# Moving the hi/lo weight split of the QKV-phase slabs from GpSimd to ScalarE plus an accumulating DMA

A Trainium2 kernel in raw Bass, reviewed for correctness before it was run.

## The reference

~~~python
import math
import jax, jax.numpy as jnp
from jax import lax
import numpy as np
D_MODEL = 1024
BATCH = 1
SEQ = 512
DEPTH = 2
N_META = 16
C_CONV = D_MODEL
CONV_K = 31
HEAD_DIM = 64
N_HEADS = D_MODEL // (2 * HEAD_DIM)
V_DIM = 2 * HEAD_DIM
Q_W = N_HEADS * 2 * HEAD_DIM
K_W = N_HEADS * 2 * HEAD_DIM
V_W = N_HEADS * V_DIM
GATE_W = 2 * D_MODEL
N_IN = 2 * C_CONV + Q_W + K_W + V_W + GATE_W
SPLITS = (2 * C_CONV, 2 * C_CONV + Q_W, 2 * C_CONV + Q_W + K_W, 2 * C_CONV + Q_W + K_W + V_W)
D_FF = 4 * D_MODEL
ROPE_THETA = 10000.0
BLOCK_Q = 128
NORM_EPS = 1e-6
SUBLN_EPS = 1e-5
kernel_name = 'hybrid_conformer_conv_diff_attn_gated'
def rms_norm(t, g, eps=NORM_EPS):
    t32 = t.astype(jnp.float32)
    y = t32 * lax.rsqrt(jnp.mean(t32 * t32, axis=-1, keepdims=True) + eps)
    return (y * g.astype(jnp.float32)).astype(t.dtype)
def layer_norm(t, g, b, eps=NORM_EPS):
    t32 = t.astype(jnp.float32)
    mu = jnp.mean(t32, axis=-1, keepdims=True)
    var = jnp.mean(jnp.square(t32 - mu), axis=-1, keepdims=True)
    y = (t32 - mu) * lax.rsqrt(var + eps)
    return (y * g.astype(jnp.float32) + b.astype(jnp.float32)).astype(t.dtype)
def rope_tables(n_pos, dim):
    inv = 1.0 / (ROPE_THETA ** (jnp.arange(0, dim, 2, dtype=jnp.float32) / dim))
    ang = jnp.arange(n_pos, dtype=jnp.float32)[:, None] * inv[None, :]
    return jnp.cos(ang), jnp.sin(ang)
def apply_rope(t, cos, sin):
    c = cos[None, :, None, None, :]
    s = sin[None, :, None, None, :]
    t32 = t.astype(jnp.float32)
    t1, t2 = jnp.split(t32, 2, axis=-1)
    return jnp.concatenate([t1 * c - t2 * s, t2 * c + t1 * s], axis=-1).astype(t.dtype)
def causal_depthwise_conv(a, w, b):
    y = lax.conv_general_dilated(a, w.reshape(CONV_K, 1, C_CONV).astype(a.dtype), window_strides=(1,),
                                 padding=[(CONV_K - 1, 0)], dimension_numbers=('NWC', 'WIO', 'NWC'),
                                 feature_group_count=C_CONV)
    return y + b
def diff_attention(q, k, v, lam):
    L = q.shape[1]
    scale = HEAD_DIM ** -0.5
    outs = []
    for i in range(L // BLOCK_Q):
        kend = (i + 1) * BLOCK_Q
        qs = q[:, i * BLOCK_Q:kend]
        ks = k[:, :kend]
        vs = v[:, :kend]
        s = jnp.einsum('bqhcd,bkhcd->bchqk', qs, ks).astype(jnp.float32) * scale
        q_pos = i * BLOCK_Q + jnp.arange(BLOCK_Q)
        k_pos = jnp.arange(kend)
        mask = k_pos[None, :] <= q_pos[:, None]
        s = jnp.where(mask, s, -jnp.inf)
        p = jax.nn.softmax(s, axis=-1)
        a = p[:, 0] - lam * p[:, 1]
        outs.append(jnp.einsum('bhqk,bkhe->bqhe', a.astype(vs.dtype), vs))
    return jnp.concatenate(outs, axis=1)
def setup_inputs(seed: int = 0) -> dict:
    key = jax.random.key(seed)
    ks = jax.random.split(key, 20)
    f32 = jnp.float32
    nrm = lambda k, shape, s: jax.random.normal(k, shape, f32) * s
    return {
        'x': nrm(ks[0], (BATCH, SEQ, D_MODEL), 1.0),
        'meta_tokens': nrm(ks[1], (N_META, D_MODEL), 1.0),
        'norm_mix': 1.0 + nrm(ks[2], (DEPTH, D_MODEL), 0.02),
        'w_in': nrm(ks[3], (DEPTH, D_MODEL, N_IN), D_MODEL ** -0.5),
        'b_glu': nrm(ks[4], (DEPTH, 2 * C_CONV), 0.02),
        'conv_w': nrm(ks[5], (DEPTH, CONV_K, C_CONV), CONV_K ** -0.5),
        'conv_b': nrm(ks[6], (DEPTH, C_CONV), 0.02),
        'conv_ln_g': 1.0 + nrm(ks[7], (DEPTH, C_CONV), 0.02),
        'conv_ln_b': nrm(ks[8], (DEPTH, C_CONV), 0.02),
        'w_pw': nrm(ks[9], (DEPTH, C_CONV, D_MODEL), C_CONV ** -0.5),
        'b_pw': nrm(ks[10], (DEPTH, D_MODEL), 0.02),
        'q_norm': 1.0 + nrm(ks[11], (DEPTH, HEAD_DIM), 0.02),
        'k_norm': 1.0 + nrm(ks[12], (DEPTH, HEAD_DIM), 0.02),
        'lambdas': nrm(ks[13], (DEPTH, 4, HEAD_DIM), 0.1),
        'subln': 1.0 + nrm(ks[14], (DEPTH, V_DIM), 0.02),
        'w_o': nrm(ks[15], (DEPTH, D_MODEL, D_MODEL), D_MODEL ** -0.5),
        'norm_mlp': 1.0 + nrm(ks[16], (DEPTH, D_MODEL), 0.02),
        'w_up': nrm(ks[17], (DEPTH, D_MODEL, D_FF), D_MODEL ** -0.5),
        'w_down': nrm(ks[18], (DEPTH, D_FF, D_MODEL), 0.5 * D_FF ** -0.5),
    }
def reference(x, meta_tokens, norm_mix, w_in, b_glu, conv_w, conv_b, conv_ln_g, conv_ln_b, w_pw, b_pw,
              q_norm, k_norm, lambdas, subln, w_o, norm_mlp, w_up, w_down):
    B, S, D = x.shape
    L = S + N_META
    Lp = -(-L // BLOCK_Q) * BLOCK_Q
    meta = jnp.broadcast_to(meta_tokens[None].astype(x.dtype), (B, N_META, D))
    h = jnp.concatenate([meta, x, jnp.zeros((B, Lp - L, D), x.dtype)], axis=1)
    cos, sin = rope_tables(Lp, HEAD_DIM)
    for l in range(DEPTH):
        lam_init = 0.8 - 0.6 * math.exp(-0.3 * l)
        u = rms_norm(h, norm_mix[l])
        proj = u @ w_in[l]
        glu_in, q, k, v, gates = jnp.split(proj, SPLITS, axis=-1)
        a = glu_in + b_glu[l]
        a = a[..., :C_CONV] * jax.nn.sigmoid(a[..., C_CONV:])
        a = causal_depthwise_conv(a, conv_w[l], conv_b[l])
        a = jax.nn.silu(layer_norm(a, conv_ln_g[l], conv_ln_b[l]))
        y_conv = a @ w_pw[l] + b_pw[l]
        q = apply_rope(rms_norm(q.reshape(B, Lp, N_HEADS, 2, HEAD_DIM), q_norm[l]), cos, sin)
        k = apply_rope(rms_norm(k.reshape(B, Lp, N_HEADS, 2, HEAD_DIM), k_norm[l]), cos, sin)
        v = v.reshape(B, Lp, N_HEADS, V_DIM)
        lp = lambdas[l].astype(jnp.float32)
        lam = jnp.exp(jnp.sum(lp[0] * lp[1])) - jnp.exp(jnp.sum(lp[2] * lp[3])) + lam_init
        o = diff_attention(q, k, v, lam)
        o = rms_norm(o, subln[l], SUBLN_EPS) * (1.0 - lam_init)
        y_attn = o.reshape(B, Lp, D)
        g_conv, g_attn = jnp.split(gates, 2, axis=-1)
        merged = jax.nn.sigmoid(g_conv) * y_conv + jax.nn.sigmoid(g_attn) * y_attn
        h = h + merged @ w_o[l]
        u = rms_norm(h, norm_mlp[l])
        h = h + jnp.square(jax.nn.relu(u @ w_up[l])) @ w_down[l]
    return h[:, N_META:N_META + S]
_drawn_inputs = setup_inputs
def setup_inputs(seed=0):
    import zlib
    import numpy as np
    out = dict(_drawn_inputs(seed))
    spreads = {}
    factors = {'norm_mix': 2.897,
     'b_glu': 5.955,
     'conv_b': 3.32,
     'conv_ln_g': 5.775,
     'conv_ln_b': 6.531,
     'b_pw': 3.861,
     'q_norm': 5.998,
     'k_norm': 7.381,
     'subln': 5.524,
     'norm_mlp': 3.897}
    for name, (base, spread) in spreads.items():
        noise = np.random.default_rng([zlib.crc32(name.encode()), seed]).standard_normal(out[name].shape)
        drawn = base * np.exp(spread * noise) if base else spread * noise
        out[name] = __import__('jax').numpy.asarray(drawn.astype(out[name].dtype))
    for name, factor in factors.items():
        out[name] = (out[name] * factor).astype(out[name].dtype)
    return out
~~~

## The kernel before

This version passed the check below.

Parts that the change does not touch are left out, as marked.

~~~python
import math
from contextlib import ExitStack
import numpy as np
import concourse.bass as bass
from concourse import mybir
ACT = mybir.ActivationFunctionType
ALU = mybir.AluOpType
AX_X = mybir.AxisListType.X
F32 = mybir.dt.float32
F32R = mybir.dt.float32r
BF16 = mybir.dt.bfloat16
I32 = mybir.dt.int32
ds = bass.ds
P = 128
LAYERS = 2
D = 1024
NT = D // P
SEQ = 512
META = 16
T = META + SEQ
TAPS = 31
PAD = TAPS - 1
HEADS = 8
HD = 64
NORM_EPS = 1e-6
SUBLN_EPS = 1e-5
SCALE = HD ** -0.5
MASKED = -1e30
ROPE_THETA = 10000.0
TOK = [(0, META)] + [(META + P * i, P) for i in range(SEQ // P)]
NTOK = len(TOK)
SLAB = NT * 2 * P
N_GLU, N_QKV, N_GATE, N_PW, N_O, N_MLP = 8, 12, 8, 4, 4, 32
S_QKV = N_GLU
S_GATE = S_QKV + N_QKV
S_PW = S_GATE + N_GATE
S_O = S_PW + N_PW
S_MLP = S_O + N_O
SLABS = S_MLP + N_MLP
MLP_ORDER = [("up", 0), ("up", 1), ("down", 0), ("up", 2), ("down", 1), ("up", 3), ("down", 2), ("down", 3)]
A_GLU, A_GATE, A_PW, A_O, A_MLP = 0, 16, 32, 40, 48
A_TILES = A_MLP + 64
V_NMIX, V_NMLP, V_BA, V_BG, V_CB, V_LNG, V_LNB, V_BPW, V_SUB, V_CW = 0, 8, 16, 24, 32, 40, 48, 56, 64, 65
V_N = V_CW + NT * TAPS
R_COS, R_SIN, R_QN, R_KN, R_LAM = 0, NTOK * HD, 2 * NTOK * HD, 2 * NTOK * HD + HD, 2 * NTOK * HD + 2 * HD
R_N = R_LAM + 4 * HD
WIDTH = [META + P * i for i in range(NTOK)]
E_OFF = [1344, 1200, 928, 528, 0]
E_N = 1360
S_AT = {4: (0, 0), 3: (1, 0), 2: (2, 0), 1: (2, 272), 0: (2, 432)}
S_TAIL = (2, 416)
FRONT = 512
GROUPS = [[2, 1, 0, "tail"], [4], [3]]
EARLY = 11
EARLY_TILES = 6
LATE = [(ch, k) for ch in range(NT) for k in range(EARLY if ch < EARLY_TILES else 0, TAPS)]
HEAD_TAPS = range(PAD - META + 1, TAPS)
BLOCK = {(4, 1): 0, (4, 2): 1, (4, 3): 2, (4, 4): 3, (3, 1): 4, (3, 2): 5, (3, 3): 6, (1, 1): 7,
         (2, 1): 8, (2, 2): 9, (0, 0): 10, (1, 0): 11, (2, 0): 12, (3, 0): 13, (4, 0): 14}
ROUNDS = [[(4, 1), (4, 2), (4, 3), (4, 4)], [(3, 1), (3, 2), (3, 3), (1, 1)], [(2, 1), (2, 2), (0, 0)],
# ... lines 61 to 102 left out
EARLY_GATES = 8
# ... lines 104 to 144 left out
ROUND = transpose_rounds()
def build(nc, x_t, w_slabs, pvecs, rows_in, ident_in, mask_in, identb_in, out, h_spill):
    ctx = ExitStack()
    with ctx:
        sem = lambda name: ctx.enter_context(nc.semaphore(name))
# ... lines 150 to 156 left out
        ROW = T * 4
        r_a, r_u, r_x, r_o = region(NT * ROW), region(2 * NT * ROW), region(NT * (T + PAD) * 4), region(NT * ROW)
        r_p, r_w = region(4 * NT * ROW), region(6 * SLAB * 4)
        h = at("h", [P, NT, T], F32, r_a)
        conv = at("conv", [P, NT, T], F32, r_a)
# ... lines 162 to 171 left out
        tap = at("tap", [P, NT, META], F32, r_o + 6 * ROW)
        relu = at("relu", [P, 2, T], F32, r_o)
        relu2 = at("relu2", [P, T], F32, r_o + 2 * ROW)
        c = r_p
        tabs = at("tabs", [P, 2, 2, NTOK, HD], F32, c); c += 4 * NTOK * HD * 4
        rtmp = at("rtmp", [P, NTOK, 2 * P], F32, c); c += NTOK * 2 * P * 4
        raw = at("raw", [P, 2, NTOK, 2 * P], F32, c); c += 2 * NTOK * 2 * P * 4
        assert EARLY_GATES * ROW <= c - r_p
        qk = at("qk", [P, 2, 2, 2, T], F32R, c); c += 8 * ROW
        v_sb = at("v_sb", [P, 2, NTOK, 2 * P], F32, c); c += 2 * NTOK * 2 * P * 4
        e = at("e", [P, 2, E_N], F32, c); c += 2 * E_N * 4
        a_t = at("a_t", [P, 15, P], F32, c); c += 15 * P * 4
        es_eps = at("es_eps", [P, 2, 8], F32, c); c += 2 * 8 * 4
        q_new = at("q_new", [P, 4 * NTOK], F32, c); c += -(-4 * NTOK * 4 // 32) * 32
        squares = at("squares", [P, 4, HD], F32, c); c += 4 * HD * 4
        assert c <= r_w
        sg = at("sg", [P, 2 * NT, T], F32, r_p)
        cact = at("cact", [P, 2, NT, T], F32R, r_p + 2 * NT * ROW)
        ln_sum, ln_mean, ln_rs, ln_t = (at(x, [P, T], F32, r_x + k * ROW) for k, x in enumerate(["ln_sum", "ln_mean", "ln_rs", "ln_t"]))
        g_tmp = at("g_tmp", [P, 2, T], F32, r_x + 4 * ROW)
        m_tmp = at("m_tmp", [P, 2, T], F32, r_x + 6 * ROW)
        u2 = at("u2", [P, 2, NT, T], F32R, r_p)
        hid_b = at("hid_b", [P, 2, NT, T], F32R, r_p + 2 * NT * ROW)
        hid = [u, hid_b]
        w_raw = at("w_raw", [P, 2, SLAB], F32, r_w)
        w_hi = at("w_hi", [P, 2, SLAB], F32R, r_w + 2 * SLAB * 4)
        w_lo = at("w_lo", [P, 2, SLAB], F32R, r_w + 4 * SLAB * 4)
        def small(name, shape, dt=F32):
            n = int(np.prod(shape[1:])) * (2 if dt == BF16 else 4)
            return at(name, shape, dt, region(n))
        r_inv = small("r_inv", [P, T])
        y = small("y", [P, NTOK, P])
        r_inv2 = small("r_inv2", [P, T])
        pvec = small("pvec", [P, V_N])
        ident = small("ident", [P, P])
        ones = small("ones", [P, P])
        maskb = small("maskb", [P, P], BF16)
        identb = small("identb", [P, P], BF16)
        tick = small("tick", [P, 1])
        lam = small("lam", [P, 4])
        sub_g = small("sub_g", [P, 1])
        ms_t = small("ms_t", [P, 8])
        rs_t = small("rs_t", [P, 8])
        eps_t = small("eps_t", [P, 8])
        ssq = small("ssq", [P, 2, 4 * NTOK])
        q_scale = small("q_scale", [P, NTOK, 4])
        nw_a = small("nw_a", [P, 20])
        nw_v = small("nw_v", [P, 20])
        nw_y = small("nw_y", [P, 20])
        mx = small("mx", [P, 2, 6])
        nb = small("nb", [P, 2, 6])
        es = small("es", [P, 2, 6])
        er = small("er", [P, 2, 6])
        osq = small("osq", [P, 6])
        assert base <= nc.sbuf_usable_end, (base, nc.sbuf_usable_end)
        psum = ctx.enter_context(nc.psum_tensor("psum", [P, 8, 512], F32))
        S_BANK, T_BANK, CONV_BANK = 2, 5, 7
        ST_BANK = (4, 7)
        SUM_BANK, SUM_COL = 6, 304
        in_landed = sem("in_landed")
        h_landed = [sem(f"h_landed{k}") for k in range(4)]
        pv_landed, rows_landed = sem("pv_landed"), sem("rows_landed")
        w_landed = [sem("w_landed0"), sem("w_landed1")]
        spilled, reloaded, stored = sem("spilled"), sem("reloaded"), sem("stored")
        w_ready, w_used = sem("w_ready"), sem("w_used")
        a_full, b_full, s_full, t_full = (sem(x) for x in ("a_full", "b_full", "s_full", "t_full"))
        st_full = sem("st_full")
        a_free, b_free, t_free = ([sem(f"{x}{k}") for k in range(2)] for x in ("a_free", "b_free", "t_free"))
        const_ready = sem("const_ready")
        h_new = sem("h_new")
        u_hi, u_ready = sem("u_hi"), sem("u_ready")
        ms_ready, sqrt_ready = sem("ms_ready"), sem("sqrt_ready")
        ln_ready = sem("ln_ready")
        glu_sig, glu_out = sem("glu_sig"), sem("glu_out")
        conv_head, centred, squared, sq_used = (sem(x) for x in ("conv_head", "centred", "squared", "sq_used"))
        var_ready, dev_ready = sem("var_ready"), sem("dev_ready")
        silu_in, silu_hi, cact_ready = sem("silu_in"), sem("silu_hi"), sem("cact_ready")
        roped, raw_clear, turned = sem("roped"), sem("raw_clear"), sem("turned")
        qk_hi = sem("qk_hi")
        max_ready, exp_done, p_ready = sem("max_ready"), sem("exp_done"), sem("p_ready")
        o_sq = sem("o_sq")
        lam_in, lam_exp = sem("lam_in"), sem("lam_exp")
        gate_out = sem("gate_out")
        m_in, m_hi, m_ready = sem("m_in"), sem("m_hi"), sem("m_ready")
        hid_hi, hid_ready = sem("hid_hi"), sem("hid_ready")
        v_chain, a_chain, p_chain = sem("v_chain"), sem("a_chain"), sem("p_chain")
        block = ctx.enter_context(nc.Block())
        def mid4(ap, n):
            return ap.rearrange("p t (o d) -> p t o d", o=1).to_broadcast([P, ap.shape[1], n, ap.shape[2]])
        def a_ps(layer, slot, full=False):
            lo, n, k = (0, T, 2) if full else span(layer)
            return psum[:, 2 * slot:2 * slot + k, 0:n // k]
        def row(ap, layer, full=False):
# ... lines 265 to 292 left out
        def conv_tap(layer, first, ch, k, begins, ends):
            w = pvec[:, ds(first * TAPS + (V_CW + ch * TAPS + k), 1)]
            x = xg[:, ds(first + ch, 1), META + k:k + T]
            done = conv[:, ds(first + ch, 1), META:T]
            acc = psum[:, CONV_BANK:CONV_BANK + 1, 0:SEQ]
            if k == 0:
                return nc.vector.tensor_scalar(acc, x, w, pvec[:, ds(first + (V_CB + ch), 1)], ALU.mult, ALU.add)
            return nc.vector.scalar_tensor_tensor(out=done if ends else acc, in0=x, scalar=w, in1=done if begins else acc, op0=ALU.mult, op1=ALU.add)
        def late_taps(chain, layer):
            for ch, k in LATE:
# ... lines 303 to 305 left out
        def _(sp):
            n = LAYERS * SLABS // 2
            slabs = w_slabs.rearrange("(i b) p c -> b i p c", b=2)
            for k, landed in enumerate(h_landed):
                if k == 1:
                    sp.dma_start(w_raw[:, 0, :], slabs[0, 0]).then_inc(w_landed[0], 16)
                sp.dma_start(h[:, 2 * k:2 * k + 2, :], x_t[:, 2 * k:2 * k + 2, :]).then_inc(landed, 16)
            for dst, src in ((ident, ident_in), (maskb, mask_in), (identb, identb_in)):
                sp.dma_start(dst[:], src).then_inc(in_landed, 16)
            sp.dma_start(w_raw[:, 1, :], slabs[1, 0]).then_inc(w_landed[1], 16)
            with sp.Fori(1, n) as i:
                for b in range(2):
                    sp.wait_ge(w_ready, 2 * i + (b - 1))
                    sp.dma_start(w_raw[:, b, :], slabs[b, ds(i, 1)].rearrange("o p c -> p (o c)")).then_inc(w_landed[b], 16)
            for i in range(NT):
                sp.wait_ge(h_new, (LAYERS - 1) * NT + i + 1)
                sp.dma_start(out[:, i, :], h[:, i, META:T]).then_inc(stored, 16)
            sp.wait_ge(stored, 16 * NT)
        @block.gpsimd
        def _(pool):
            chain = Count(pool, p_chain)
            def split(b, nth, first=False):
                pool.wait_ge(w_landed[b], 16 * nth + 16)
                if not first:
                    pool.wait_ge(w_used, 2 * nth + (b - 1))
                nc.gpsimd.tensor_tensor(tick[:], ones[:, 0:1], ones[:, 0:1], ALU.mult)
                chain.link(nc.gpsimd.tensor_scalar(w_hi[:, b, :], w_raw[:, b, :], 1.0, 1.0, ALU.mult, ALU.mult))
                for c in range(0, SLAB, SLAB // 4):
                    last = nc.gpsimd.tensor_tensor(w_lo[:, b, c:c + SLAB // 4], w_raw[:, b, c:c + SLAB // 4], w_hi[:, b, c:c + SLAB // 4], ALU.subtract)
                last.then_inc(w_ready, 1)
            def splits(first, last):
                with pool.Fori(0, last - first) as i:
                    chain.enter(i, 2)
                    for b in range(2):
                        split(b, i + first)
                chain.leave(last - first)
            def head_taps(layer):
                if 0 not in q_tiles(layer):
                    return
                pool.wait_ge(glu_out, (layer + 1) * NT)
                taps = pvec[:, V_CW:V_CW + NT * TAPS].rearrange("p (c k) -> p c k", k=TAPS)
                bias = pvec[:, V_CB:V_CB + NT].rearrange("p (c o) -> p c o", o=1)
                acc = conv[:, :, 0:META]
                for k in HEAD_TAPS:
                    w, x = taps[:, :, k:k + 1].to_broadcast([P, NT, META]), xg[:, :, k:k + META]
                    if k == HEAD_TAPS[0]:
                        chain.link(nc.gpsimd.tensor_tensor(acc, x, w, ALU.mult))
                        chain.link(nc.gpsimd.tensor_tensor(acc, acc, bias.to_broadcast([P, NT, META]), ALU.add))
                    else:
                        chain.link(nc.gpsimd.tensor_tensor(tap[:], x, w, ALU.mult))
                        ins = nc.gpsimd.tensor_tensor(acc, acc, tap[:], ALU.add)
                        if k == TAPS - 1:
                            announce(pool, ins, conv_head, 1)
                        else:
                            chain.link(ins)
                    yield
            def turn(layer, pair, x):
                b_read_wait(pool, b_before(layer, pair) + b_of(layer, "qk"[x]))
                nth = (layer * 4 + pair) * 2 + x
                if nth:
                    pool.wait_ge(roped, nth)
                x4 = raw[:, x].rearrange("p t (g d) -> p t g d", d=HD)
                t4 = rtmp[:].rearrange("p t (g d) -> p t g d", d=HD)
                H2 = HD // 2
                nc.gpsimd.tensor_tensor(t4[:, :, :, 0:H2], x4[:, :, :, H2:HD], mid4(tabs[:, x, 1, :, 0:H2], 4), ALU.mult)
                nc.gpsimd.tensor_tensor(t4[:, :, :, H2:HD], x4[:, :, :, 0:H2], mid4(tabs[:, x, 1, :, H2:HD], 4), ALU.mult).then_inc(turned, 1)
            pool.wait_ge(const_ready, 1)
            for b in range(2):
                split(b, 0, first=True)
            done = 1
            for layer in range(LAYERS):
                s0 = layer * SLABS + S_QKV
                splits(done, s0 // 2)
                split(0, s0 // 2)
                split(1, s0 // 2)
                taps = head_taps(layer)
                for s in range(s0 + 2, s0 + N_QKV + 2):
                    pair, x = (s - 2 - s0) // 3, (s - 2 - s0) % 3 - 1
                    for _ in range(2):
                        next(taps, None)
                    if x >= 0:
                        turn(layer, pair, x)
                    split(s % 2, s // 2)
                for _ in taps:
                    pass
                done = (s0 + N_QKV + 2) // 2
            splits(done, LAYERS * SLABS // 2)
        @block.tensor
        def _(pe):
            def a_tile(layer, slot, b, col, src, full=False, waits=None, blocks=range(NT)):
                lo, n, k = (0, T, 2) if full else span(layer)
                n //= k
                for kc in blocks:
                    if waits:
                        pe.wait_ge(waits[0], waits[1] + kc + 1)
                    cut = slice(kc * 2 * P + col * P, kc * 2 * P + col * P + P)
                    for m, (w, part) in enumerate([(w_hi, 0), (w_hi, 1), (w_lo, 0)]):
                        for j in range(k):
                            at0 = lo + j * n
                            last = nc.tensor.matmul(psum[:, 2 * slot + j, 0:n], w[:, b, cut], src[:, part, kc, at0:at0 + n],
                                                    start=(kc == 0 and m == 0), stop=(kc == NT - 1 and m == 2))
                return last
            def a_slabs(layer, slab, tile, n_turns, src, ready, full=False, hook=None):
                s0, n0 = layer * SLABS + slab, layer * A_TILES + tile
                def body(i, hook=None):
                    for b in range(2):
                        pe.wait_ge(w_ready, i * 2 + (s0 + b + 1))
                        for col in range(2):
                            third = full and isinstance(i, int) and b == 1 and col == 0
                            if (n0 or b or not isinstance(i, int)) and not third:
# ... lines 416 to 426 left out
            def partition_sums(layer, ready, value, src, full=False, cols=False):
# ... lines 428 to 430 left out
                for j in range(k):
                    last = nc.tensor.matmul(psum[:, SUM_BANK + j if full else ST_BANK[j], 0:n], ones[:], src[:, lo + j * n:lo + j * n + n], start=True, stop=True)
                if cols:
                    for t, (t0, tn) in enumerate(TOK):
                        last = nc.tensor.matmul(psum[0:tn, SUM_BANK, SUM_COL + 2 * t:SUM_COL + 2 * t + 2], src[:, t0:t0 + tn], ones[:, 0:2], start=True, stop=True)
                last.then_inc(st_full, 1)
            def b_tile(layer, n, b, t, half):
# ... lines 438 to 440 left out
                for kc in range(NT) if half is None else range(half * NT // 2, (half + 1) * NT // 2):
                    for m, (part, w) in enumerate([(0, w_hi), (1, w_hi), (0, w_lo)]):
                        last = nc.tensor.matmul(psum[0:tn, n % 2, 0:2 * P], u[:, part, kc, t0:t0 + tn], w[:, b, kc * 2 * P:(kc + 1) * 2 * P],
                                                start=(kc == 0 and m == 0), stop=(kc == NT - 1 and m == 2))
# ... lines 445 to 451 left out
            def scores(layer, hh, c):
                done = (layer * HEADS + hh) * 2 + c
                round_wait(pe, ROUND["k", layer, hh // 2, hh % 2])
                rows64 = slice(HD * c, HD * c + HD)
# ... lines 456 to 463 left out
                for n, group in enumerate(GROUPS):
                    if done:
                        pe.wait_ge(exp_done, 3 * (done - 1) + n + 1)
                    for i in group:
                        if i == "tail":
# ... lines 469 to 521 left out
            def early_gate(layer, k, part):
                slab, n = layer * SLABS + S_GATE + k // 2, layer * A_TILES + A_GATE + k
                if part == 0:
                    if k % 2 == 0:
                        pe.wait_ge(w_ready, slab + 1)
                    if k:
                        pe.wait_ge(a_free[(k - 1) % 2], (n - 1) // 2 + 1)
# ... lines 529 to 535 left out
            for layer in range(LAYERS):
# ... lines 537 to 540 left out
                for stage in range(5):
                    tiles, n = b_tiles(layer), b_before(layer, stage)
                    for step, x, *c in schedule(layer, stage):
                        if step == "tile":
                            what, t = tiles[x]
                            slab = layer * SLABS + S_QKV + 3 * stage + "vqk".index(what)
                            pe.wait_ge(w_ready, slab + 1)
                            b_tile(layer, n + x, slab % 2, t, c[0])
                        elif step == "gate":
# ... lines 550 to 579 left out
        def _(act):
            chain = Count(act, a_chain)
            link = chain.link
            def norm_tile(i, k, par, layer, gain, dst, full=False):
# ... lines 584 to 586 left out
                nc.scalar.activation(sq[:, par, lo:lo + n],
                                     h[:, ds(i, 1), lo:lo + n].rearrange("p o n -> p (o n)"), ACT.Square)
                nc.scalar.mul(dst[:, 0, ds(i, 1), lo:lo + n].rearrange("p o n -> p (o n)"),
                              h[:, ds(i, 1), lo:lo + n].rearrange("p o n -> p (o n)"), pvec[:, ds(gain + i, 1)]).then_inc(u_hi, 1)
            def b_evict(layer, pair, j, what, t):
                n = b_before(layer, pair) + j
                tn = TOK[t][1]
                s = layer * SLABS + S_QKV + 3 * pair + "vqk".index(what)
                if t == NTOK - 1:
                    act.wait_ge(w_used, s + 1)
                else:
                    act.wait_ge(b_full, n + 1 - (layer * N_QKV + 3 * pair + "vqk".index(what)))
                if what == "v":
                    if pair == 0 and t == 0:
                        act.wait_ge(raw_clear, layer + 1)
                    if t == 0 and (layer or pair > 1):
                        before = ("pv", layer, 2 * pair - 3) if pair > 1 else ("pv", layer - 1, HEADS - 1)
                        act.wait_ge(t_full, ROUND[before] + 1)
                        if pair > 1 and 0 in q_tiles(layer):
                            act.wait_ge(t_full, ROUND["o0", layer, 2 * pair - 3] + 1)
                    nc.scalar.mul(v_sb[0:tn, pair % 2, t, :], psum[0:tn, n % 2, 0:2 * P], rs_t[0:tn, t:t + 1]).then_inc(b_free[n % 2], 1)
                else:
                    x = "qk".index(what)
                    if pair:
                        act.wait_ge(t_full, ROUND["k", layer, pair - 1, 1] + 1)
                    nc.scalar.copy(raw[0:tn, x, t, :], psum[0:tn, n % 2, 0:2 * P])
                    act.wait_ge(b_free[(n - 1) % 2], (n - 1) // 2 + 1)
                    for g in range(4):
                        last = nc.scalar.activation(squares[0:tn, g, :], psum[0:tn, n % 2, g * HD:(g + 1) * HD], ACT.Square, accum_out=ssq[0:tn, x, 4 * t + g:4 * t + g + 1])
                    last.then_inc(b_free[n % 2], 1)
            def exps(layer, hh, c):
                g = (layer * HEADS + hh) * 2 + c
                act.wait_ge(max_ready, 2 * g + 1)
                if c == 0 and hh:
                    act.wait_ge(t_full, ROUND["p", layer, hh - 1, 3] + 1)
                x = hh % 2 * 2 + c
                for group in GROUPS:
                    if group == [3]:
                        act.wait_ge(max_ready, 2 * g + 2)
                    for i in group:
                        if i == "tail":
                            bank, at0 = S_TAIL
                            ins = nc.scalar.activation(e[:, c, E_OFF[4] + FRONT:E_OFF[4] + T], psum[:, S_BANK + bank, at0:at0 + T - FRONT], ACT.Exp,
                                                       bias=nb[:, c, 4:5], scale=q_scale[:, 4, x:x + 1], accum_out=es[:, c, 5:6])
                        elif i in q_tiles(layer):
                            tn, w = TOK[i][1], min(WIDTH[i], FRONT)
                            bank, at0 = S_AT[i]
                            ins = nc.scalar.activation(e[0:tn, c, E_OFF[i]:E_OFF[i] + w], psum[0:tn, S_BANK + bank, at0:at0 + w], ACT.Exp,
                                                       bias=nb[0:tn, c, i:i + 1], scale=q_scale[0:tn, i, x:x + 1], accum_out=es[0:tn, c, i:i + 1])
                    ins.then_inc(exp_done, 1)
            def at_evict(layer, hh, half):
                g = layer * HEADS + hh
                if g:
                    act.wait_ge(t_full, ROUND[last_pv(layer, hh)] + 1)
                    if 0 in q_tiles(layer) and hh:
                        act.wait_ge(t_full, ROUND["o0", layer, hh - 1] + 1)
                for r in (2 * half, 2 * half + 1):
                    n = ROUND["p", layer, hh, r]
                    act.wait_ge(t_full, n + 1)
                    k, kn = (2 if r == 2 else 4), (META if r == 3 else P)
                    b0 = BLOCK[ROUNDS[r][0]]
                    last = nc.scalar.copy(a_t[0:kn, b0:b0 + k, :], psum[0:kn, T_BANK + n % 2, 0:k * P].rearrange("p (a b) -> p a b", a=k))
                    if r == 2 and 0 in q_tiles(layer):
                        last = nc.scalar.copy(a_t[0:META, BLOCK[0, 0], 0:META], psum[0:META, T_BANK + n % 2, 2 * P:2 * P + META])
                    last.then_inc(t_free[n % 2], 1)
            def o_squares(layer, hh):
# ... lines 653 to 658 left out
                if 0 in q_tiles(layer):
                    n = ROUND["o0", layer, hh]
                    act.wait_ge(t_full, n + 1)
                    link(nc.scalar.activation(y[0:META, 0, :], psum[0:META, T_BANK + n % 2, 0:P], ACT.Square, accum_out=osq[0:META, 0:1]))
                    nc.scalar.copy(y[0:META, 0, :], psum[0:META, T_BANK + n % 2, 0:P]).then_inc(t_free[n % 2], 1)
                for i in range(1, NTOK):
                    last = nc.scalar.activation(y[:, i, :], psum[:, T_BANK + pv % 2, (i - 1) * P:i * P], ACT.Square, accum_out=osq[:, i:i + 1])
                last.then_inc(o_sq, 1)
            def y_evict(layer, hh):
# ... lines 668 to 670 left out
                act.wait_ge(t_full, n + 1)
                nc.scalar.mul(o_t[:, hh, META:T], psum[:, T_BANK + n % 2, :], sub_g[:, 0:1]).then_inc(t_free[n % 2], 1)
                if 0 in q_tiles(layer):
                    n = ROUND["y0", layer, hh]
                    act.wait_ge(t_full, n + 1)
                    nc.scalar.mul(o_t[:, hh, 0:META], psum[:, T_BANK + n % 2, 0:META], sub_g[:, 0:1]).then_inc(t_free[n % 2], 1)
            def qk_evict(layer, pair, name, head):
                x = "qk".index(name)
                if head == 0:
                    n = ROUND["meta", layer, pair]
                    act.wait_ge(t_full, n + 1)
                    x0 = 0 if 0 in q_tiles(layer) else 1
                    nc.scalar.copy(qk[:, x0:2, :, 0, 0:META], psum[:, T_BANK + n % 2, 2 * x0 * META:4 * META].rearrange("p (x h m) -> p x h m", x=2 - x0, h=2)).then_inc(qk_hi, 1)
                for hh in range(2) if head is None else [head]:
                    n = ROUND[name, layer, pair, hh]
                    act.wait_ge(t_full, n + 1)
                    nc.scalar.copy(qk[:, x, hh, 0, META:T], psum[:, T_BANK + n % 2, :]).then_inc(qk_hi, 1)
            act.wait_ge(const_ready, 1)
            for layer in range(LAYERS):
# ... lines 690 to 734 left out
                for i in range(NT):
                    act.wait_ge(silu_in, layer * NT + i + 1)
                    link(nc.scalar.activation(conv[:, i, lo:lo + n], conv[:, i, lo:lo + n], ACT.Silu,
                                              bias=pvec[:, V_LNB + i:V_LNB + i + 1], scale=pvec[:, V_LNG + i:V_LNG + i + 1]))
                    nc.scalar.copy(cact[:, 0, i, lo:lo + n], conv[:, i, lo:lo + n]).then_inc(silu_hi, 1)
                gate_sigmoid(EARLY_GATES + 4, 2 * NT)
                act.wait_ge(cact_ready, (layer + 1) * NT)
                act.dma_start(h[:], h_spill if layer else x_t).then_inc(reloaded, 16)
                with act.Fori(0, NT // 2) as i:
                    for j in range(2):
                        act.wait_ge(m_in, i * 2 + (layer * NT + j + 1))
                        nc.scalar.copy(u[:, 0, ds(i * 2 + j, 1), lo:lo + n].rearrange("p o n -> p (o n)"), m_tmp[:, j, lo:lo + n]).then_inc(m_hi, 1)
                k0 = (layer * 2 + 1) * NT
                with act.Fori(0, NT // 2) as i:
# ... lines 749 to 776 left out
        def _(dve):
            chain = Count(dve, v_chain)
            link = chain.link
            V = nc.vector
            def norm_tile(i, k, par, layer, gain, dst, full=False):
                lo, n, _ = (0, T, 2) if full else span(layer)
                dve.wait_ge(u_hi, k + 1)
                link(V.tensor_tensor(sumsq[:, lo:lo + n], sumsq[:, lo:lo + n], sq[:, par, lo:lo + n], ALU.add))
                announce(dve, V.scalar_tensor_tensor(out=dst[:, 1, ds(i, 1), lo:lo + n], in0=h[:, ds(i, 1), lo:lo + n],
                                              scalar=pvec[:, ds(gain + i, 1)], in1=dst[:, 0, ds(i, 1), lo:lo + n],
                                              op0=ALU.mult, op1=ALU.subtract), u_ready, k + 1)
            def newton(y_, v_, t_):
                link(V.tensor_tensor(t_, y_, y_, ALU.mult))
                link(V.scalar_tensor_tensor(out=t_, in0=t_, scalar=-0.5, in1=v_, op0=ALU.mult, op1=ALU.mult))
                link(V.scalar_tensor_tensor(out=y_, in0=t_, scalar=1.5, in1=y_, op0=ALU.add, op1=ALU.mult))
            def rsqrt(n):
                v_, y_, t_ = nw_v[:, 0:n], nw_y[:, 0:n], nw_a[:, 0:n]
                link(V.tensor_scalar(t_.bitcast(I32), v_.bitcast(I32), 1, None, ALU.logical_shift_right))
                link(V.tensor_scalar(y_.bitcast(I32), t_.bitcast(I32), -1.0, float(0x5f3759df), ALU.mult, ALU.add))
                for _ in range(3):
                    newton(y_, v_, t_)
            def rope_stats(layer, pair, x):
                b_read_wait(dve, b_before(layer, pair) + b_of(layer, "qk"[x]))
                link(V.scalar_tensor_tensor(out=nw_v[:].rearrange("p (t g) -> p t g", g=4), in0=ssq[:, x, :].rearrange("p (t g) -> p t g", g=4), scalar=1.0 / HD,
                                            in1=eps_t[:, 0:NTOK].rearrange("p (t o) -> p t o", o=1).to_broadcast([P, NTOK, 4]), op0=ALU.mult, op1=ALU.add))
                rsqrt(4 * NTOK)
                if x == 0:
                    link(V.tensor_scalar(q_new[:], nw_y[:], SCALE, None, ALU.mult))
            def rope(layer, pair, x):
                nth = (layer * 4 + pair) * 2 + x
                if x == 0:
                    chain.mark(V.tensor_copy(q_scale[:].rearrange("p t g -> p (t g)"), q_new[:]))
                dve.wait_ge(turned, nth + 1)
                x4 = raw[:, x].rearrange("p t (g d) -> p t g d", d=HD)
                link(V.tensor_tensor(x4, x4, mid4(tabs[:, x, 0], 4), ALU.mult))
                if x == 0:
                    announce(dve, V.tensor_tensor(raw[:, x], raw[:, x], rtmp[:], ALU.add), roped, nth + 1)
                else:
                    link(V.tensor_tensor(raw[:, x], raw[:, x], rtmp[:], ALU.add))
                    r3 = raw[:, x].rearrange("p t (g d) -> p (t g) d", d=HD)
                    announce(dve, V.tensor_tensor(r3, r3, bcast(nw_y[:], HD), ALU.mult), roped, nth + 1)
            def bcast(ap, n):
                return ap.rearrange("p (g o) -> p g o", o=1).to_broadcast([P, ap.shape[1], n])
            def mid(ap, n):
                return ap.rearrange("p (o d) -> p o d", o=1).to_broadcast([P, n, ap.shape[1]])
            def add_square(layer, i):
# ... lines 823 to 826 left out
                else:
                    ins = V.tensor_tensor(ln_sum[:, lo:lo + n], ln_sum[:, lo:lo + n], m_tmp[:, i % 2, lo:lo + n], ALU.add)
                announce(dve, ins, sq_used, layer * NT + i + 1)
            def silu_lo(layer, i):
# ... lines 831 to 856 left out
            def combine(layer, hh):
                g = layer * HEADS + hh
                dve.wait_ge(exp_done, 3 * 2 * (g + 1))
                link(V.tensor_tensor(es[:, :, 4:5], es[:, :, 4:5], es[:, :, 5:6], ALU.add))
                chain.mark(V.scalar_tensor_tensor(out=es_eps[:, hh % 2, 0:NTOK], in0=es[:, 0, 0:NTOK], scalar=SUBLN_EPS, in1=es[:, 0, 0:NTOK], op0=ALU.mult, op1=ALU.mult))
                link(V.reciprocal(er[:, 0, 0:NTOK], es[:, 1, 0:NTOK]))
                link(V.scalar_tensor_tensor(out=er[:, 1, 0:NTOK], in0=er[:, 0, 0:NTOK], scalar=lam[:, 3:4], in1=es[:, 0, 0:NTOK], op0=ALU.mult, op1=ALU.mult))
                for i in q_tiles(layer):
                    tn = TOK[i][1]
                    cut = slice(E_OFF[i], E_OFF[i] + WIDTH[i])
                    ins = V.scalar_tensor_tensor(out=e[0:tn, 0, cut], in0=e[0:tn, 1, cut], scalar=er[0:tn, 1, i:i + 1], in1=e[0:tn, 0, cut],
                                                 op0=ALU.mult, op1=ALU.add)
                    if i == 4:
                        announce(dve, ins, p_ready, g + 1)
# ... lines 871 to 873 left out
            def subln_stats(layer, hh):
                g = layer * HEADS + hh
                dve.wait_ge(o_sq, g + 1)
                link(V.scalar_tensor_tensor(out=nw_v[:, 0:NTOK], in0=osq[:, 0:NTOK], scalar=1.0 / P, in1=es_eps[:, hh % 2, 0:NTOK], op0=ALU.mult, op1=ALU.add))
                rsqrt(NTOK)
            def subln(layer, hh, stats=True):
# ... lines 880 to 913 left out
            def gate(layer, k):
                a_wait(dve, layer, S_GATE, A_GATE, k // 2, k % 2)
                slot = 0 if k < EARLY_GATES else k % 2
                V.tensor_tensor(row(sg[:, k, :], layer), a_ps(layer, slot), row(r_inv[:], layer), ALU.mult).then_inc(a_free[k % 2], 1)
            V.memset(ones[:], 1.0).then_inc(const_ready, 1)
            for buf in (es, mx, osq, ms_t, ssq):
                link(V.memset(buf[:], 1.0))
            for layer in range(LAYERS):
# ... lines 922 to 929 left out
                dve.wait_ge(st_full, layer * 4 + 1)
                announce(dve, V.tensor_scalar(row(r_inv2[:], layer, True), st_ps(layer, True), 1.0 / D, NORM_EPS, ALU.mult, ALU.add), ms_ready, layer + 1)
                dve.wait_ge(sqrt_ready, layer + 1)
                link(V.reciprocal(r_inv[:], r_inv[:]))
                newton(r_inv[:], r_inv2[:], glu_a[:, 1, :])
                link(V.memset(xg[:, :, 0:PAD], 0.0))
                def glu_body(i):
# ... lines 937 to 944 left out
                    for j in range(2):
# ... lines 946 to 952 left out
                        announce(dve, V.scalar_tensor_tensor(out=xg[:, ds(k, 1), PAD:PAD + T], in0=glu_a[:, j:j + 1, :], scalar=pvec[:, ds(k + V_BA, 1)],
                                                      in1=glu_s[:, j:j + 1, :], op0=ALU.add, op1=ALU.mult), glu_out, k + (layer * NT + 1))
                        some_early(6)
                glu_body(0)
                for t, (t0, tn) in enumerate(TOK):
                    link(V.tensor_scalar(ms_t[0:tn, t:t + 1], psum[0:tn, SUM_BANK, SUM_COL + 2 * t:SUM_COL + 2 * t + 1], 1.0 / D, NORM_EPS, ALU.mult, ALU.add))
                link(V.tensor_scalar(eps_t[:], ms_t[:], NORM_EPS, None, ALU.mult))
                link(V.tensor_copy(nw_v[:, 0:8], ms_t[:]))
# ... lines 961 to 964 left out
                link(V.tensor_tensor(lp[:, :, 0, :], lp[:, :, 0, :], lp[:, :, 1, :], ALU.mult))
                announce(dve, V.tensor_reduce(lam[:, 0:2], lp[:, :, 0, :], AX_X, ALU.add), lam_in, layer + 1)
                link(V.tensor_scalar(sub_g[:], pvec[:, V_SUB:V_SUB + 1], 1.0 - lam_init, None, ALU.mult))
                H2 = HD // 2
# ... lines 969 to 1135 left out
def kernel(**inputs):
# ... lines 1137 to 1171 left out
    rep = lambda v: np.tile(v.reshape(1, -1), (P, 1))
# ... lines 1173 to 1177 left out
    for name, a in [("x_t", x_t), ("w_slabs", w_slabs), ("pvecs", pvecs), ("rows", rows), ("ident", ident), ("mask", mask), ("identb", ident.astype(ml_dtypes.bfloat16))]:
        arrays[name] = np.ascontiguousarray(a)
        args.append(nc.dram_tensor(name, arrays[name].shape, mybir.dt.from_np(arrays[name].dtype), kind="ExternalInput").ap())
    out = nc.dram_tensor("out", (P, NT, SEQ), F32, kind="ExternalOutput").ap()
    spill = nc.dram_tensor("h_spill", (P, NT, T), F32, kind="Internal").ap()
# ... lines 1183 to 1186 left out
~~~

## The change

During the QKV phase GpSimd is busy with head taps and rotary turns, so the change takes the weight split of twelve slabs per layer away from its arithmetic. ScalarE writes `w_hi` as the rounded slab and `w_lo` as its negative as soon as it has evicted the last tile of the slab two before. GpSimd then issues a DMA that adds the raw fp32 slab from DRAM onto `w_lo`, seen through the fp32 alias `w_sum`, which leaves raw minus high. A one-column GpSimd instruction after the DMA has landed raises `w_ready`, so the other engines keep their old waits.

~~~diff
--- before.py
+++ after.py
@@ -195,8 +195,9 @@
         hid = [u, hid_b]
         w_raw = at("w_raw", [P, 2, SLAB], F32, r_w)
         w_hi = at("w_hi", [P, 2, SLAB], F32R, r_w + 2 * SLAB * 4)
         w_lo = at("w_lo", [P, 2, SLAB], F32R, r_w + 4 * SLAB * 4)
+        w_sum = at("w_sum", [P, 2, SLAB], F32, r_w + 4 * SLAB * 4)
         def small(name, shape, dt=F32):
             n = int(np.prod(shape[1:])) * (2 if dt == BF16 else 4)
             return at(name, shape, dt, region(n))
         r_inv = small("r_inv", [P, T])
@@ -233,8 +234,9 @@
         pv_landed, rows_landed = sem("pv_landed"), sem("rows_landed")
         w_landed = [sem("w_landed0"), sem("w_landed1")]
         spilled, reloaded, stored = sem("spilled"), sem("reloaded"), sem("stored")
         w_ready, w_used = sem("w_ready"), sem("w_used")
+        w_high, w_added = sem("w_high"), sem("w_added")
         a_full, b_full, s_full, t_full = (sem(x) for x in ("a_full", "b_full", "s_full", "t_full"))
         st_full = sem("st_full")
         a_free, b_free, t_free = ([sem(f"{x}{k}") for k in range(2)] for x in ("a_free", "b_free", "t_free"))
         const_ready = sem("const_ready")
@@ -332,8 +334,14 @@
                 chain.link(nc.gpsimd.tensor_scalar(w_hi[:, b, :], w_raw[:, b, :], 1.0, 1.0, ALU.mult, ALU.mult))
                 for c in range(0, SLAB, SLAB // 4):
                     last = nc.gpsimd.tensor_tensor(w_lo[:, b, c:c + SLAB // 4], w_raw[:, b, c:c + SLAB // 4], w_hi[:, b, c:c + SLAB // 4], ALU.subtract)
                 last.then_inc(w_ready, 1)
+            def add_raw(s, done):
+                pool.wait_ge(w_high, done)
+                pool.dma_start(w_sum[:, s % 2, :], w_slabs[s], accum_op=ALU.add).then_inc(w_added, 16)
+            def added(done):
+                pool.wait_ge(w_added, 16 * done)
+                nc.gpsimd.tensor_tensor(tick[:], ones[:, 0:1], ones[:, 0:1], ALU.mult).then_inc(w_ready, 1)
             def splits(first, last):
                 with pool.Fori(0, last - first) as i:
                     chain.enter(i, 2)
                     for b in range(2):
@@ -384,9 +392,11 @@
                     for _ in range(2):
                         next(taps, None)
                     if x >= 0:
                         turn(layer, pair, x)
-                    split(s % 2, s // 2)
+                    nth = layer * N_QKV + s - 1 - s0
+                    add_raw(s, nth)
+                    added(nth)
                 for _ in taps:
                     pass
                 done = (s0 + N_QKV + 2) // 2
             splits(done, LAYERS * SLABS // 2)
@@ -613,8 +623,15 @@
                     act.wait_ge(b_free[(n - 1) % 2], (n - 1) // 2 + 1)
                     for g in range(4):
                         last = nc.scalar.activation(squares[0:tn, g, :], psum[0:tn, n % 2, g * HD:(g + 1) * HD], ACT.Square, accum_out=ssq[0:tn, x, 4 * t + g:4 * t + g + 1])
                     last.then_inc(b_free[n % 2], 1)
+                if t == NTOK - 1:
+                    w_high_part(layer, s + 2)
+            def w_high_part(layer, s):
+                b = s % 2
+                act.wait_ge(w_landed[b], 16 * (s // 2) + 16)
+                nc.scalar.copy(w_hi[:, b, :], w_raw[:, b, :])
+                nc.scalar.mul(w_lo[:, b, :], w_raw[:, b, :], -1.0).then_inc(w_high, 1)
             def exps(layer, hh, c):
                 g = (layer * HEADS + hh) * 2 + c
                 act.wait_ge(max_ready, 2 * g + 1)
                 if c == 0 and hh:
~~~

## The check

The check is the build for the chip, then a run in the instruction-level simulator with its race detector on. The run must end, and the outputs must be finite and agree with the reference within bounds. The ways it can end:

A. it passes
B. a data race: two accesses to the same memory (SBUF, PSUM or DRAM) that nothing orders, a PSUM bank conflict among them
C. a semaphore race: a wait that different increments can meet, or an increment or clear that is not ordered with a wait and can change what the wait sees
D. deadlock or hang: instructions wait on each other for ever, whether the build finds the cycle, the simulator stops, or the run times out
E. NaN or inf turns up in an output or on the way
F. wrong values: finite, but they differ from the reference by more than the check allows
G. a read of memory that was never written or still holds another tile's data, or an access out of bounds
H. the build refuses the kernel: no space, an operand or instruction that the hardware rules do not allow, or a check of the builder such as low-precision accumulation
I. the chip stops the program with an error

## The review, before the run

**Counts.** `b_evict` reaches `t == NTOK - 1` once per slab, for s0 to s0+11. So `w_high_part(layer, s + 2)` covers s0+2 to s0+13, exactly the GpSimd loop. `nth = layer * N_QKV + s - 1 - s0` runs 1..12, then 13..24, matching `w_high`. `w_added` reaches 16·nth with one DMA in flight. `w_ready` still rises once per slab, from GpSimd only. No semaphore race found.

**w_hi / w_lo reuse.** Slab s goes into buffer s%2, last used by slab s-2. ScalarE has already passed `act.wait_ge(w_used, s + 1)` for that earlier slab, the same bound as the old split. Safe.

**w_raw.** ScalarE waits `w_landed[b] >= 16*(s//2)+16`. SP refills only after `w_ready >= s+1`, which follows `w_high`. Safe.

**Accumulate.** The -1.0 write precedes `w_high`, GpSimd waits before issuing, and it waits for the full 16 before `w_ready`. PE, and the later `splits`, are ordered behind that. Safe.

**Deadlock.** ScalarE's new wait needs only slab s landed. SP needs `w_ready >= s-1` for that, and PE has already used slab s-2. For q and k slabs, `turn` already waited for the same eviction. For v slabs, GpSimd has already turned the previous pair's k. PE cannot reach slab s without passing s-1. No cycle.

**Numerics.** Both ScalarE writes round the same value, with opposite sign. The fp32 sum is therefore the residual, whose significant bits are the low ones that rounding dropped. The error should stay negligible even if the matmul rounds it again.

**Legality.** The Trainium skill's DMA page ties accumulation and casts to GpSimd-issued DMAs. The DMA is issued there, and the F32 alias avoids a cast. A row is 2048 elements, exactly that page's CCE maximum. Shapes agree: `w_slabs[s]` and `w_sum[:, s % 2, :]` are both [P, SLAB].

**Least trusted place: `tick`.** `added` writes `tick[:]` and increments `w_ready`, but GpSimd never waits for that write before the next `added` writes the same column. In `split`, the write was followed by `chain.link(nc.gpsimd.tensor_scalar(w_hi...))`. That self-wait proved the earlier `tick` done before the next one. The replacement has no link.

Head taps hide the gap at first, since each step links. There are 16 taps (`range(15, 31)`), two per iteration, so they run out after eight of twelve iterations. In a layer where `0 not in q_tiles(layer)` there are none.

For a tapless iteration s+1, the other waits do not cover `tick` of slab s (call it tick_s):
- `w_high` for s+1 needs slab s-1 used and slab s+1 landed. Both rest on `w_ready >= s`, which tick_{s-1} raised.
- `turn` waits on evictions of slab s-1 and on `roped`.
- `w_added` orders the new DMA, not the earlier GpSimd write.

The first iteration without taps in a layer that has them is s0+10, so the first exposed pair is s0+9 and s0+10. The step from s0+13 into `splits` is exposed too: its `w_landed` and `w_used` waits reach only `w_ready` s0+13.

The existing code treats same-engine write-after-write as needing a wait. `squares` has four separate slices, and ScalarE waits on its own earlier `b_free` before rewriting them. The scratch Square into `y[0:META, 0, :]` is linked before the copy over it. This points to a detector that does not accept program order for two writes. The stored value is always 1.0, so the numbers would not suffer; only the detector would object. The remaining doubt is whether it exempts GpSimd, or counts the DMA issue as ordering.

Chances: A 0.29, B 0.52, C 0.03, D 0.04, E 0.01, F 0.04, G 0.01, H 0.05, I 0.01

Forecast: B

## The result

The version read memory that it had not written, or went out of bounds.

~~~text
RuntimeError: Attempt to read data for sbuf tensor w_sum_87 (id: 44) accessed memory that's potentially conflicting with
  - w_lo_86 (line 156, 
~~~

## The repair

A later version passed the same check. Against the failing version:

~~~diff
--- before.py
+++ after.py
@@ -190,31 +190,32 @@
         ln_sum, ln_mean, ln_rs, ln_t = (at(x, [P, T], F32, r_x + k * ROW) for k, x in enumerate(["ln_sum", "ln_mean", "ln_rs", "ln_t"]))
         g_tmp = at("g_tmp", [P, 2, T], F32, r_x + 4 * ROW)
         m_tmp = at("m_tmp", [P, 2, T], F32, r_x + 6 * ROW)
         u2 = at("u2", [P, 2, NT, T], F32R, r_p)
         hid_b = at("hid_b", [P, 2, NT, T], F32R, r_p + 2 * NT * ROW)
         hid = [u, hid_b]
         w_raw = at("w_raw", [P, 2, SLAB], F32, r_w)
         w_hi = at("w_hi", [P, 2, SLAB], F32R, r_w + 2 * SLAB * 4)
         w_lo = at("w_lo", [P, 2, SLAB], F32R, r_w + 4 * SLAB * 4)
-        w_sum = at("w_sum", [P, 2, SLAB], F32, r_w + 4 * SLAB * 4)
         def small(name, shape, dt=F32):
             n = int(np.prod(shape[1:])) * (2 if dt == BF16 else 4)
             return at(name, shape, dt, region(n))
         r_inv = small("r_inv", [P, T])
         y = small("y", [P, NTOK, P])
         r_inv2 = small("r_inv2", [P, T])
         pvec = small("pvec", [P, V_N])
         ident = small("ident", [P, P])
         ones = small("ones", [P, P])
         maskb = small("maskb", [P, P], BF16)
         identb = small("identb", [P, P], BF16)
         tick = small("tick", [P, 1])
+        added_tick = at("added_tick", [P, LAYERS * N_QKV], F32, c); c += LAYERS * N_QKV * 4
+        assert c <= r_w
         lam = small("lam", [P, 4])
         sub_g = small("sub_g", [P, 1])
         ms_t = small("ms_t", [P, 8])
         rs_t = small("rs_t", [P, 8])
         eps_t = small("eps_t", [P, 8])
         ssq = small("ssq", [P, 2, 4 * NTOK])
         q_scale = small("q_scale", [P, NTOK, 4])
         nw_a = small("nw_a", [P, 20])
         nw_v = small("nw_v", [P, 20])
@@ -331,22 +332,22 @@
                 if not first:
                     pool.wait_ge(w_used, 2 * nth + (b - 1))
                 nc.gpsimd.tensor_tensor(tick[:], ones[:, 0:1], ones[:, 0:1], ALU.mult)
                 chain.link(nc.gpsimd.tensor_scalar(w_hi[:, b, :], w_raw[:, b, :], 1.0, 1.0, ALU.mult, ALU.mult))
                 for c in range(0, SLAB, SLAB // 4):
                     last = nc.gpsimd.tensor_tensor(w_lo[:, b, c:c + SLAB // 4], w_raw[:, b, c:c + SLAB // 4], w_hi[:, b, c:c + SLAB // 4], ALU.subtract)
                 last.then_inc(w_ready, 1)
             def add_raw(s, done):
                 pool.wait_ge(w_high, done)
-                pool.dma_start(w_sum[:, s % 2, :], w_slabs[s], accum_op=ALU.add).then_inc(w_added, 16)
+                pool.dma_start(w_lo[:, s % 2, :], w_slabs[s], accum_op=ALU.add).then_inc(w_added, 16)
             def added(done):
                 pool.wait_ge(w_added, 16 * done)
-                nc.gpsimd.tensor_tensor(tick[:], ones[:, 0:1], ones[:, 0:1], ALU.mult).then_inc(w_ready, 1)
+                nc.gpsimd.tensor_tensor(added_tick[:, done - 1:done], ones[:, 0:1], ones[:, 0:1], ALU.mult).then_inc(w_ready, 1)
             def splits(first, last):
                 with pool.Fori(0, last - first) as i:
                     chain.enter(i, 2)
                     for b in range(2):
                         split(b, i + first)
                 chain.leave(last - first)
             def head_taps(layer):
                 if 0 not in q_tiles(layer):
                     return
~~~

## Which parts matter

Each of these was run through the same check:

- only the part of the repair at lines 212 to 212 (from `lam = small("lam", [P, 4])`) of the failing version: read memory that it had not written, or went out of bounds, as before
- the repair without its part at lines 199 to 199 (from `w_sum = at("w_sum", [P, 2, SLAB], F32, r_w + 4 * SLAB * 4)`) of the failing version: passed the check

## Why

The new tensor `w_sum` is a second name for bytes that belong to `w_lo`. Both are placed at `r_w + 4 * SLAB * 4` with shape `[P, 2, SLAB]`; only the dtype differs, F32 against F32R. In the printed code, everything written to those bytes before the first accumulate is written under the name `w_lo`. In `w_high_part`, ScalarE does `nc.scalar.mul(w_lo[:, b, :], w_raw[:, b, :], -1.0).then_inc(w_high, 1)`, and the older `split` also writes `w_lo`.

GpSimd then waits for `w_high` and issues `pool.dma_start(w_sum[:, s % 2, :], w_slabs[s], accum_op=ALU.add)`. An accumulating DMA reads its destination before writing it. That read goes through `w_sum`, under which nothing had yet been written.

The simulator follows memory by tensor as well as by address. It refuses an SBUF read like this DMA's, through one tensor, of bytes that still hold another tensor's data. The message says this: a read for `w_sum_87` touched memory that is potentially conflicting with `w_lo_86`. The DMA line is the only use of `w_sum`, so the read must be the accumulate's read of its own destination.

The message names no trip. Counted from the code, `s0` is 8 in layer 0 and the loop starts at `s0 + 2`. The first accumulate is therefore slab 10, into buffer 0, with `nth` equal to 1. All 2048 columns of that half were last written as `w_lo`, so that first DMA already meets the condition.

Waits do not help. `w_high` and `w_added` order the accesses in time, but the objection is to the name.

**What repairs it.** The line that matters is `pool.dma_start(w_lo[:, s % 2, :], w_slabs[s], accum_op=ALU.add)`. ScalarE's write, the DMA's read and write, and PE's read now all use one tensor. No second name is left for the simulator to refuse. The destination is now F32R. The Trainium skill's DMA page says a float32r destination always casts and that casts and accumulates belong to GpSimd-issued DMAs, so this is legal there, and the repaired version passed.

**What the runs of parts decide.** Adding only the declaration of `added_tick`, with its assert, left the failure as it was. The repair with the `w_sum` declaration kept passed. So declaring `w_sum` without using it did no harm in this check, and deleting it is tidying. What fails is reading through it.

**What is not settled.** The change from `tick[:]` to `added_tick[:, done - 1:done]` gives each of the 24 calls its own column. It cannot affect a read of `w_sum`. It answers a different worry, repeated writes to one column with no self-wait between them. No run has the DMA line changed and `tick` kept, so whether the race detector would then have objected is open.

## On a chip

Nothing shown says this fault would do harm on a chip: both names are the same addresses of 4-byte elements, and `w_high`, `w_added` and `w_ready` order the write, the accumulate and the later reads, so the objection looks like the checker's alone. This rests on the code; no chip run is shown. Whether the matmul gives the same result from the unrounded F32 residual left through `w_sum` as from one stored as float32r is not shown either.

## The review in hindsight

The review missed the fault and gave G 0.01. Two steps were right as far as they went but stopped short. Under "Accumulate" it says "The -1.0 write precedes `w_high`, GpSimd waits before issuing" and closes the item as safe. It checked when the bytes are written but not through which tensor. Under "Legality" it says "the F32 alias avoids a cast" and takes the alias as an advantage, without asking whether the simulator accepts a read through it.

The code invited the question. `w_sum` appears in its declaration and in one DMA, and that DMA reads it; no line writes it first. Where the printed `rsqrt` wants the same stored values at another dtype it takes a view of one tensor, as in `t_.bitcast(I32)`. Where `conv` overlays `h`, the code loads `h` again with `act.dma_start(h[:], h_spill if layer else x_t)` in each layer. The alias was not needed for legality either, since the DMA page the review relied on allows casts from GpSimd.

The forecast rested on `tick`. The missing self-wait is really there, and the later version does give each write its own column. But this run stopped on the alias, so it neither confirms nor refutes a race there.

## What to carry to other kernels

When a change places a second tensor over live bytes to see them at another dtype, check the name as well as the address and the order: the simulator here refused a read through a tensor when the bytes had been written through another. Count the destination of an accumulating DMA as a read, and ask which tensor last wrote it. If the dtype difference is the only reason for the alias, see whether the issuing engine may cast: on GpSimd the accumulate straight into the float32r tensor passed.
